# A change to a kernel

A Trainium2 kernel in raw Bass. Each change is traced through the code before it is run; then its result is given, and at the end why.

## The inputs

From the reference program:

~~~python
D_MODEL = 1024
BATCH = 1
SEQ = 256
DEPTH = 2
GRID_W = 64
CTX_LEN = 256
N_EVEN = (DEPTH + 1) // 2
N_ODD = DEPTH // 2
EPS = 1e-6
ROPE_HEAD_DIM = 64
ROPE_FREQS = ROPE_HEAD_DIM // 4
ROPE_BASE = 10000.0
SC_WIDTH = D_MODEL // 2
DA_HEADS = 4
DA_HEAD_DIM = ROPE_HEAD_DIM
DA_V_DIM = 2 * DA_HEAD_DIM
DA_QK_WIDTH = DA_HEADS * 2 * DA_HEAD_DIM
DA_WIDTH = DA_HEADS * DA_V_DIM
Q_BLOCK = 128
EVEN_SPLITS = (SC_WIDTH, 2 * SC_WIDTH, 3 * SC_WIDTH, 3 * SC_WIDTH + DA_QK_WIDTH, 3 * SC_WIDTH + 2 * DA_QK_WIDTH)
EVEN_IN = 3 * SC_WIDTH + 2 * DA_QK_WIDTH + DA_WIDTH
EVEN_OUT = SC_WIDTH + DA_WIDTH
POOL_WINDOWS = (2, 4, 8, 16)
POOL_RADII = tuple(w // 2 for w in POOL_WINDOWS)
POOL_GROUPS = 4
POOL_WIDTH = D_MODEL // 2
POOL_GROUP_DIM = POOL_WIDTH // POOL_GROUPS
RET_HEADS = 4
RET_QK_DIM = ROPE_HEAD_DIM
RET_V_DIM = 2 * RET_QK_DIM
RET_QK_WIDTH = RET_HEADS * RET_QK_DIM
RET_WIDTH = RET_HEADS * RET_V_DIM
RET_CHUNK = 128
ODD_OUT = POOL_WIDTH + RET_WIDTH
CHUNK = 64
def setup_inputs(seed=0):
    out = dict(first_inputs(seed))
    for name, value in second_inputs(seed + 1).items():
        if name != "x":
            out[name + "_2"] = value
    return out
def setup_inputs(seed=0):
    import zlib
    import numpy as np
    out = dict(_drawn_inputs(seed))
    spreads = {}
    factors = {'da_q_norm': 8.0,
     'da_k_norm': 8.0,
     'da_lq1': 8.0,
     'da_lk1': 8.0,
     'da_lq2': 8.0,
     'da_lk2': 8.0,
     'da_subln_g': 5.304,
     'pool_scale': 5.709,
     'ret_gn_g': 8.0,
     'ffn_conv_b': 8.0,
     'gdn_norm_w_2': 8.0,
     'hgrn_lb_logits_2': 8.0,
     'hgrn_norm_w_2': 8.0,
     'gla_w_gk2_2': 3.185,
     'gla_b_gk_2': 8.0,
     'gla_norm_w_2': 22.282}
    for name, (base, spread) in spreads.items():
        noise = np.random.default_rng([zlib.crc32(name.encode()), seed]).standard_normal(out[name].shape)
        drawn = base * np.exp(spread * noise) if base else spread * noise
        out[name] = __import__('jax').numpy.asarray(drawn.astype(out[name].dtype))
    for name, factor in factors.items():
        out[name] = (out[name] * factor).astype(out[name].dtype)
    return out
~~~

## The kernel

This version passes the check below. Parts that the changes do not touch are left out, as marked.

~~~python
import math
from contextlib import ExitStack, contextmanager
import numpy as np
import concourse.bass as bass
from concourse import mybir
from concourse.alu_op_type import AluOpType as ALU
F32 = mybir.dt.float32
F32R = mybir.dt.float32r
U32 = mybir.dt.uint32
ACT = mybir.ActivationFunctionType
AX_X = mybir.AxisListType.X
P = 128
D = 1024
KC = D // P
T = 256
# ... lines 16 to 22 left out
SLOTS = 4
AHEAD = SLOTS - 1
PARTS = (8, 8, 6)
BANKS = 4
# ... lines 27 to 30 left out
HG = 8
# ... lines 32 to 44 left out
class Signal:
# ... lines 46 to 52 left out
    def inc(self, by=1):
        self._of("sent")[1] += by
        return self.sem, by
    def sent(self):
        return self.sem, self._value("sent") + self.ahead
    def due(self, who, n=1):
        self._of(who)[1] += n
        return self.sem, self._value(who) + self.ahead
    def free(self, who, n=1):
        self._of(who)[1] += n
        return self.sem, self._value(who)
    def seen(self, who, back=0):
        return self.sem, self._value(who) + self.ahead - back
@contextmanager
def repeat(eng, trips, *counts):
    with eng.Fori(0, trips) as i:
        for s, who, per in counts:
            t = s._of(who)
            t[0], t[1], t[2], t[3] = t[0] + t[1], 0, i, per
        yield i
    for s, who, per in counts:
        t = s._of(who)
        assert t[1] == per, (who, t, per)
        t[0], t[1], t[2] = t[0] + per * trips, 0, None
def build(nc, a, out, stop=None):
    with ExitStack() as ctx:
# ... lines 79 to 83 left out
        def signal(name, ahead=0):
            s = Signal(ctx.enter_context(nc.semaphore(name)), ahead)
            signals.append(s)
            return s
# ... lines 88 to 90 left out
        X = sb("X", [P, KC, 2 * T])
        M = sb("M", [P, KC, T])
        R = sb("R", [P, 8, 512])
        W = sb("W", [P, 8, 512])
        VC, NV = vector_columns()
        vec = sb("vec", [P, NV])
        ident, ones, halves, swap = (sb(n, [P, P]) for n in ("ident", "ones", "halves", "swap"))
# ... lines 98 to 107 left out
        small = sb("small", [P, 160])
        eps = sb("eps", [P, 2])
        credit = sb("credit", [P, 16])
        with nc.sbuf_tensor("Pj", [P, 24, 2 * T], F32) as Pj:
# ... lines 112 to 119 left out
        P2 = Pj[:, :, :].rearrange("p c (a t) -> p (c a) t", a=2)
# ... lines 121 to 125 left out
        gb = psum("gb", [P, BANKS, 512])
        mb = psum("mb", [P, 3, 512])
        sbank = psum("sbank", [P, 512])
# ... lines 129 to 141 left out
        gemm_out = signal("gemm_out")
        gemm_taken = signal("gemm_taken", BANKS)
        dve_step = signal("dve_step")
        act_step = signal("act_step")
        stored = signal("stored")
        silu_c_ready = signal("silu_c_ready")
        mod_turned = signal("mod_turned")
        mod_ready = signal("mod_ready")
        sq_ready = signal("sq_ready")
# ... lines 151 to 156 stand in the diff
        centred = signal("centred")
        normed = signal("normed")
        affine = signal("affine")
# ... lines 160 to 166 stand in the diff
        gn_sum = signal("gn_sum")
        gn_rs = signal("gn_rs")
        gn_y = signal("gn_y")
        gn_hi = signal("gn_hi")
# ... lines 171 to 211 left out
        def _(sp):
            sp.dma_start(vec[:, :], a["vec"]).then_inc(*vec_in.inc(16))
            start = 0
            for name, n, kind in plan:
                down = name.startswith("down")
                src = a[name]
                def load(chunk, part, slot, after):
# ... lines 219 to 222 left out
                    sp.dma_start(raw[:, slot, 0:blocks, :].rearrange("p k n -> p (k n)"),
                                 of[:, part * KC * P:(part * KC + blocks) * P]).then_inc(loaded[slot].sem, 16)
# ... lines 225 to 232 left out
                if start == 0:
                    sp.dma_start(X[:, :, :], a["x"]).then_inc(*x_in.inc(16))
                with sp.Fori(0, (n - peel) // per) as i:
                    for u in range(per):
                        g, t = start + peel + u - SLOTS, peel + u
                        by, first = used(g)
# ... lines 239 to 241 left out
        def _(pool):
# ... lines 243 to 247 left out
            nc.gpsimd.memset(ones[:, :], 1.0).then_inc(*const_made.inc())
# ... lines 249 to 252 left out
            def load(t, u):
                pool.dma_start(mod_ring[u], a["mod_later"][bass.ds(t, 1)].rearrange("a p n -> p (a n)")).then_inc(mod_loaded[u].sem, 16)
# ... lines 255 to 279 left out
        def split_hi(act, slot):
# ... lines 281 to 283 left out
            act.wait_ge(*gemm_out.seen("act"))
            nc.scalar.activation(w_hi[:, slot], raw[:, slot], ACT.Identity).then_inc(*hi_ready.inc())
# ... lines 286 to 298 left out
        act_counts = ((hi_ready, "sent", BANKS), *((loaded[s], "act", 16) for s in range(SLOTS)), (gemm_out, "act", BANKS),
                      (gemm_taken, "act", BANKS))
        dve_counts = ((lo_ready, "sent", BANKS), (hi_ready, "dve", BANKS), (gemm_out, "dve", BANKS), (gemm_taken, "dve", BANKS))
        def act_tile(act, tiles=1, wait=False):
            for _ in range(tiles):
                split_hi(act, ahead["act"].next())
                here = gemm_out.due("act")
            if wait:
                act.wait_ge(*here)
        def dve_tile(dve, tiles=1):
# ... lines 309 to 320 left out
        def pe_group(pe, first, n, ready):
            for u in range(first, first + AHEAD):
                pe.wait_ge(*lo_ready.due("pe"))
                pe.wait_ge(*gemm_taken.free("pe"))
            for k in range(KC):
                ready(k)
                for u in range(first, first + AHEAD):
                    last = pe_block(gb[:, u % BANKS, 0:n], u % SLOTS, k, Xs[:, k, 0:n], Xs[:, KC + k, 0:n], k == 0, k == KC - 1)
                    if k == KC - 1:
                        last.then_inc(*gemm_out.inc())
        def pe_features(pe, tiles, n, ready=None):
            def tile(u):
                pe.wait_ge(*lo_ready.due("pe"))
                pe.wait_ge(*gemm_taken.free("pe"))
                for k in range(KC):
                    last = pe_block(gb[:, u % BANKS, 0:n], u % SLOTS, k, Xs[:, k, 0:n], Xs[:, KC + k, 0:n], k == 0, k == KC - 1)
                last.then_inc(*gemm_out.inc())
# ... lines 338 to 343 left out
                with repeat(pe, (tiles - peel) // SLOTS, (gemm_out, "sent", SLOTS), (gemm_taken, "pe", SLOTS), (lo_ready, "pe", SLOTS)):
                    for u in range(SLOTS):
                        tile(u)
        def pe_tokens(pe, tiles, n):
            with repeat(pe, tiles // SLOTS, (gemm_out, "sent", SLOTS), (gemm_taken, "pe", SLOTS), (lo_ready, "pe", SLOTS)):
                for u in range(0, SLOTS, 2):
                    pe.wait_ge(*lo_ready.due("pe", 2))
                    pe.wait_ge(*gemm_taken.free("pe", 2))
                    per = n // P // 2
                    for t in range(n // P):
                        to = gb[:, u + t // per, (t % per) * T:(t % per + 1) * T].rearrange("p (a c) -> p a c", a=2)
                        cols = slice(t * P, (t + 1) * P)
                        for k in range(KC):
                            h, l = w_hi[:, u:u + 2, k, :], w_lo[:, u:u + 2, k, :]
                            nc.tensor.matmul(to, Xs[:, k, cols], h, start=k == 0, stop=False)
# ... lines 359 to 378 stand in the diff
                pe.wait_ge(*gemm_taken.free("pe"))
# ... lines 380 to 390 stand in the diff
                    loaded[s].due("pe", 16 * runs[0] // SLOTS)
            for m in range(KC):
                pe.wait_ge(*gemm_taken.free("pe"))
                for part, blocks in enumerate(PARTS):
                    slot = (3 * m + part) % SLOTS
                    pe.wait_ge(*(lo_ready.due("pe") if split else loaded[slot].due("pe", 16)))
                    for b in range(blocks):
                        k = KC * part + b
                        if m == 0:
                            pe.wait_ge(*gemm_taken.seen("pe", 2 * FC + 1 - 2 * (k + 1)))
                        to = gb[:, m % BANKS, 0:n]
                        if split:
                            last = pe_block(to, slot, b, hid[:, 0, k, :], hid[:, 1, k, :], k == 0, k == FC - 1)
# ... lines 404 to 413 stand in the diff
            if table["now"] != name:
                nc.scalar.preload_act_table_set(name)
                table["now"] = name
        LN_EXP, SILU = "natural_log_exp_and_others", "silu_and_others"
        def act_squares(act, n, tiles):
            use_table(LN_EXP)
# ... lines 420 to 431 stand in the diff
                act.wait_ge(*normed.due("act"))
                for s in range(n // T):
                    t = normed_tile(m, n)[:, s * T:(s + 1) * T]
                    affine_of = dict(bias=modv[:, layer, 24 * norm + m, s:s + 1], scale=modA[:, layer, norm, m, s:s + 1])
                    if n == T:
                        nc.scalar.activation(Xs[:, m, 0:T], t, ACT.Identity, **affine_of)
                    last = nc.scalar.activation(t, t, ACT.Identity, **affine_of)
                last.then_inc(*affine.inc())
# ... lines 440 to 447 stand in the diff
                    dve.wait_ge(*h_ready.sent())
                nc.vector.tensor_tensor(normed_tile(m, n)[:, 0:n], X[:, m, 0:n], W[:, 3, 0:n], ALU.mult).then_inc(*normed.inc())
            norm(0)
            norm(1)
            for m in range(KC):
                if m + 2 < KC:
                    norm(m + 2)
                dve.wait_ge(*affine.due("dve"))
                if n == T:
                    nc.vector.tensor_tensor(Xs[:, KC + m, 0:T], work[:, m, :], Xs[:, m, 0:T], ALU.subtract).then_inc(*h_ready.inc())
                else:
                    dve_split(dve, normed_tile(m, n)[:, 0:n], m, n, h_ready)
        def pe_h(pe):
            def ready(k):
                pe.wait_ge(*h_ready.due("pe"))
            return ready
        def link(dve, ins):
            ins.then_inc(*dve_step.inc())
            dve.wait_ge(*dve_step.sent())
# ... lines 467 to 469 left out
        def dve_ln(dve, split=True):
            dve.wait_ge(*mean_done.due("dve"))
            nc.vector.tensor_scalar(W[:, 2, T:2 * T], mb[:, 2, 0:T], 1.0 / D, None, ALU.mult).then_inc(*mean_kept.inc())
            dve.wait_ge(*mean_kept.sent())
            def centre(m):
                nc.vector.tensor_tensor(work[:, m, :], X[:, m, 0:T], W[:, 2, T:2 * T], ALU.subtract).then_inc(*centred.inc())
            def norm(m):
                dve.wait_ge(*centred.due("dve"))
# ... lines 478 to 484 stand in the diff
            norm(0)
            norm(1)
            for m in range(KC):
                if m + 3 < KC:
                    centre(m + 3)
                if m + 2 < KC:
                    norm(m + 2)
                dve.wait_ge(*affine.due("dve"))
                if split:
                    nc.vector.tensor_tensor(Xs[:, KC + m, 0:T], X[:, m, 0:T], Xs[:, m, 0:T], ALU.subtract).then_inc(*h_ready.inc())
        def act_ln(act, which, i, split=True):
            mean_done.due("act")
            act.wait_ge(*mean_kept.due("act"))
            nc.scalar.activation(W[:, 2, 0:T], W[:, 2, T:2 * T], ACT.Square).then_inc(*mean_squared.inc())
            act.wait_ge(*moments.due("act"))
            alink(act, nc.scalar.activation(W[:, 3, 0:T], W[:, 3, 0:T], ACT.Ln, bias=eps[:, 1:2]))
            nc.scalar.activation(W[:, 3, T:2 * T], W[:, 3, 0:T], ACT.Exp, scale=-0.5).then_inc(*rstd_ready.inc())
            for m in range(KC):
                act.wait_ge(*normed.due("act"))
                gain = dict(bias=vcol(f"{which}_b", KC * i + m), scale=vcol(f"{which}_g", KC * i + m))
# ... lines 505 to 515 stand in the diff
                if layer is None:
                    last = nc.vector.scalar_tensor_tensor(out=X[:, m, 0:T], in0=X[:, m, 0:T], scalar=DN_ALPHA,
                                                          in1=gb[:, m % BANKS, 0:T], op0=ALU.mult, op1=ALU.add)
                else:
                    for s in range(n // T):
                        cols = slice(s * T, (s + 1) * T)
                        last = nc.vector.scalar_tensor_tensor(out=X[:, m, cols], in0=gb[:, m % BANKS, cols],
                                                              scalar=modv[:, layer, part * KC + m, s:s + 1],
                                                              in1=X[:, m, cols], op0=ALU.mult, op1=ALU.add)
# ... lines 525 to 531 stand in the diff
            def pair(i):
                for u in range(2):
                    j = i * 2 + u
                    ab, bb = gb[:, 2 * u, 0:n], gb[:, 2 * u + 1, 0:n]
                    here = gemm_out.due("dve")
                    if conv:
                        dve.wait_ge(*here)
                        at = lambda c: vec[:, bass.ds(i * 2 + (u + c), 1)] if not isinstance(i, int) else vec[:, j + c:j + c + 1]
                        tap = [at(VC["ffn_conv"] + 66 * layer + 22 * t) for t in range(3)]
                        t = W[:, 6 + u, 0:n]
                        t3, a3 = (z.rearrange("p (s t) -> p s t", t=T) for z in (t, ab))
                        link(dve, nc.vector.tensor_scalar(t, ab, tap[1], at(VC["ffn_conv_b"] + 22 * layer), ALU.mult, ALU.add))
                        link(dve, nc.vector.scalar_tensor_tensor(out=t3[:, :, 1:T], in0=a3[:, :, 0:T - 1], scalar=tap[0],
                                                                 in1=t3[:, :, 1:T], op0=ALU.mult, op1=ALU.add))
                        nc.vector.scalar_tensor_tensor(out=t3[:, :, 0:T - 1], in0=a3[:, :, 1:T], scalar=tap[2],
                                                       in1=t3[:, :, 0:T - 1], op0=ALU.mult, op1=ALU.add).then_inc(*conv_done.inc())
                    dve_tile(dve, 1 if conv else 2)
                    dve.wait_ge(*gemm_out.due("dve"))
# ... lines 550 to 561 left out
            steps = 2 * ((2 if conv else 0) + (2 if split else 0))
            last = 0 if split else 1
            with repeat(dve, FC // 2 - last, *dve_counts, (gemm_taken, "sent", 4), (silu_done, "dve", 2),
                        *(((dve_step, "sent", steps),) if steps else ()), *(((conv_done, "sent", 2),) if conv else ())) as i:
# ... lines 566 to 569 left out
        def act_ffn(act, layer, n, split=True):
            conv = layer is not None
            use_table(SILU)
            def pair():
                for u in range(2):
# ... lines 575 to 583 stand in the diff
                pair()
            ahead["act"].skip(4 * (FC // 2 - last - 1))
            if last:
                pair()
        def act_keep(act, chunks, to, src, func=ACT.Identity):
            if func == ACT.Silu:
                use_table(SILU)
            with repeat(act, chunks // BANKS, *act_counts, (gemm_taken, "sent", BANKS)) as i:
                for u in range(BANKS):
                    act_tile(act, 1, wait=True)
# ... lines 594 to 596 left out
        def act_keep_tokens(act, tiles, n, to):
            per = n // P // 2
            with repeat(act, tiles // BANKS, *act_counts, (gemm_taken, "sent", BANKS)) as i:
                for u in range(0, BANKS, 2):
                    act_tile(act, 2, wait=True)
                    gemm_taken.due("act", 2)
                    for b in range(2):
                        nc.scalar.activation(to(i * 2 + u // 2)[:, b * per:(b + 1) * per, :],
                                             gb[:, u + b, 0:per * T].rearrange("p (t n) -> p t n", n=T), ACT.Identity).then_inc(*gemm_taken.inc())
# ... lines 606 to 621 left out
        def gn_act(act, srcs, scale, ys=None, out=0, parts=1):
            use_table(LN_EXP)
            def squares(i):
                nc.scalar.activation(squares_of(i, srcs[i]), srcs[i], ACT.Square, scale=scale ** 0.5).then_inc(*gn_sq.inc())
            def root(i, n):
# ... lines 627 to 630 left out
                nc.scalar.activation(W[:, 6 + i % 2, 0:n], W[:, 6 + i % 2, 0:n], ACT.Exp, scale=-0.5).then_inc(*gn_rs.inc())
            def hi(i):
                act.wait_ge(*gn_y.due("act"))
                nc.scalar.activation(gn_rows(i, ys[i], out), ys[i], ACT.Identity).then_inc(*gn_hi.inc())
# ... lines 635 to 661 left out
        def gn_dve_out(dve, items, parts=1, out=0):
            n = 2 * T // parts
            def gated(i):
# ... lines 665 to 668 left out
                for q in range(len(gains)):
                    at = slice(q, q + 1) if len(gains) > 1 else slice(0, 2)
                    nc.vector.scalar_tensor_tensor(out=gate[:, at], in0=src[:, at], scalar=gains[q], in1=gate[:, at],
                                                   op0=ALU.mult, op1=ALU.mult).then_inc(*dve_step.inc())
            def apply(i):
                src, gains, gate = items[i]
                gn_root(dve, i, n)
                dve.wait_ge(*dve_step.sent())
# ... lines 677 to 697 left out
        def gn_out_act(act, items, scale, out=0, parts=1):
            gn_act(act, [z[0] for z in items], scale, [z[0] if z[2] is None else z[2] for z in items], out, parts)
        def rope_pe(pe, src, i, wait):
            wait()
            pe.wait_ge(*roped.free("pe"))
            nc.tensor.matmul(free_banks[i % 2][:, 0:T], swap[:, :], src[:, 0:T], start=True, stop=True).then_inc(*turned.inc())
        def rope_dve(dve, src, i):
            dve.wait_ge(*turned.due("dve"))
            dve.wait_ge(*roped.sent())
            nc.vector.tensor_tensor(W[:, 2, 0:T], src[:, 0:T], rope_cos[:, :], ALU.mult).then_inc(*dve_step.inc())
            link(dve, nc.vector.tensor_tensor(W[:, 2, T:2 * T], free_banks[i % 2][:, 0:T], rope_sin[:, :], ALU.mult))
            nc.vector.tensor_tensor(src[:, 0:T], W[:, 2, 0:T], W[:, 2, T:2 * T], ALU.add).then_inc(*roped.inc())
        mod_row = Pflat[0:2, 0:MOD_TILES * P]
        def pe_mod(pe):
            pe.wait_ge(*silu_c_ready.due("pe"))
            with repeat(pe, MOD_TILES // SLOTS, (gemm_out, "sent", SLOTS), (gemm_taken, "pe", SLOTS),
                        *((loaded[s], "pe", 16) for s in range(SLOTS))):
                for u in range(SLOTS):
                    pe.wait_ge(*loaded[u].due("pe", 16))
                    pe.wait_ge(*gemm_taken.free("pe"))
                    for k in range(KC):
                        last = nc.tensor.matmul(gb[0:2, u, 0:P], silu_c[:, k, :], raw[:, u, k, :], start=k == 0, stop=k == KC - 1)
                    last.then_inc(*gemm_out.inc())
            pe.wait_ge(*consts_rest.due("pe", 16 * len(FIRST_CONSTS)))
            pe.wait_ge(*gemm_taken.seen("pe"))
# ... lines 723 to 725 left out
        def act_mod(act):
            use_table(SILU)
            act.wait_ge(*vec_in.due("act", 16))
            nc.scalar.activation(silu_c[:, :, :].rearrange("p k s -> p (k s)"), vcol("c", 0, 16), ACT.Silu).then_inc(*silu_c_ready.inc())
# ... lines 730 to 732 left out
            with repeat(act, MOD_TILES // BANKS, (gemm_out, "act", BANKS), (gemm_taken, "act", BANKS), (gemm_taken, "sent", BANKS)) as i:
                for u in range(BANKS):
                    act.wait_ge(*gemm_out.due("act"))
                    gemm_taken.due("act")
                    nc.scalar.activation(row[:, bass.ds(i * BANKS + u, 1), :], gb[0:2, u, 0:P], ACT.Identity).then_inc(*gemm_taken.inc())
            act.wait_ge(*c_rows_in.due("act", 16))
            nc.scalar.activation(M[:, :, :], M[:, :, :], ACT.Silu).then_inc(*c_rows_ready.inc())
        def mod_scale(layer, norm):
            g = vcol(f"norm{norm + 1}_g", KC * layer, KC).unsqueeze(2).broadcast_to([P, KC, 2])
            scale = modv[:, layer, 8 * (3 * norm + 1):8 * (3 * norm + 2), :]
# ... lines 743 to 751 left out
        def dve_mod_tile(dve, layer, chunk, u):
            dve.wait_ge(*mod_loaded[u].due("dve", 16))
            at = slice(chunk, chunk + 1) if isinstance(chunk, int) else bass.ds(chunk, 1)
            sums = small[:, 80 + 2 * u:82 + 2 * u]
            product = W[:, 2:4, :].rearrange("p c t -> p (c t)")
            for s in range(2):
                last = nc.vector.tensor_tensor_reduce(mod_ring[u] if s else product, mod_ring[u], c_rows[:, s, :], 1.0, 0.0, ALU.mult, ALU.add,
                                                      sums[:, s:s + 1])
                link(dve, last)
            b = vec[:, VC["mod_b"] + 48 * layer:VC["mod_b"] + 48 * layer + 48]
            nc.vector.tensor_tensor(modv[:, layer, at, :], sums.unsqueeze(1), b[:, at].unsqueeze(2).broadcast_to([P, 1, 2]),
                                    ALU.add).then_inc(*mod_used.inc())
# ... lines 764 to 775 left out
        def pe_even(pe):
            pe.wait_ge(*lam_prod.due("pe"))
            nc.tensor.matmul(mb[:, 2, 0:2], ones[0:64, :], small[0:64, 0:2], start=True, stop=True).then_inc(*lam_sum.inc())
# ... lines 779 to 783 left out
            pe.wait_ge(*roped.seen("pe"))
# ... lines 785 to 794 left out
            for u, (h, b) in enumerate(UNITS):
# ... lines 796 to 802 left out
                if b == 0:
                    pe.wait_ge(*head_kept.free("pe"))
# ... lines 805 to 811 left out
            def ready(k):
                pe.wait_ge(*(mix_ready.due("pe") if k < 4 else gn_applied.due("pe")))
            pe_out(pe, 2 * T, ready, warm=7)
        def act_even(act):
            use_table(LN_EXP)
            act.wait_ge(*lam_sum.due("act"))
            nc.scalar.activation(small[:, 2:4], mb[:, 2, 0:2], ACT.Exp).then_inc(*lam_exp.inc())
# ... lines 819 to 845 left out
        def dve_even(dve):
# ... lines 847 to 861 left out
            for c in range(4):
# ... lines 863 to 865 left out
                tap = [vcol("sc_conv", 4 * t + c) for t in range(3)]
# ... lines 867 to 904 left out
        def pe_odd(pe):
# ... lines 906 to 925 left out
            for i in range(4):
                pe.wait_ge(*roped.free("pe"))
# ... lines 928 to 937 left out
            pe.wait_ge(*roped.seen("pe"))
            pe.wait_ge(*act_a.due("pe"))
            def score(h):
                rows = slice(64 * (h % 2), 64 * (h % 2) + 64)
                if h >= 2:
                    pe.wait_ge(*mixed.seen("pe"))
# ... lines 944 to 949 left out
            for h in range(HR):
                pe.wait_ge(*mixed.due("pe"))
                pe.wait_ge(*head_kept.free("pe"))
# ... lines 953 to 959 left out
            def ready(k):
# ... lines 961 to 965 left out
        def act_odd(act):
            alink(act, nc.scalar.activation(small[:, 48:56], vcol("decay", 0, 8), ACT.Exp))
            nc.scalar.activation(lg, small[:, 48:56], ACT.Identity, scale=-1.0).then_inc(*act_step.inc())
            for i in range(4):
                n = T if i < 2 else 2 * T
                act_tile(act, 1, wait=True)
                gemm_taken.due("act")
                nc.scalar.activation(Pj[:, i, 0:n], gb[:, i, 0:n], ACT.Identity).then_inc(*gemm_taken.inc())
# ... lines 974 to 976 left out
            for i in range(4):
                act_tile(act, 1, wait=True)
                gemm_taken.due("act")
                nc.scalar.activation(Pj[:, 10 + i, 0:T], gb[:, i, 0:T], ACT.Silu).then_inc(*gemm_taken.inc())
            nc.scalar.activation(small[:, 158:159], eps[:, 0:1], ACT.Identity).then_inc(*kept.inc())
            act.wait_ge(*pe_a.due("act"))
            nc.scalar.activation(pooled, gb[:, 0:2, :].rearrange("p c (g t) -> p (c g) t", g=2), ACT.Identity).then_inc(*act_a.inc())
# ... lines 984 to 990 left out
            for h in range(HR):
# ... lines 992 to 994 left out
                nc.scalar.activation(wb, bwd, ACT.Exp, scale=lg[:, 4 + h:5 + h]).then_inc(*decay_exp.inc())
            decay_used.due("act")
            for h in range(HR):
                act.wait_ge(*head_out.due("act"))
                nc.scalar.activation(M[:, 4 + h, :], mb[:, h % 2, 0:T], ACT.Identity).then_inc(*head_kept.inc())
# ... lines 1000 to 1002 left out
        def dve_odd(dve):
# ... lines 1004 to 1009 left out
            for h in range(HR):
                dve.wait_ge(*decay_exp.due("dve"))
                for z, mask in ((wf, fwd_mask), (wb, bwd_mask)):
                    nc.vector.tensor_tensor(z[:, 0, :], z[:, 0, :], mask, ALU.mult).then_inc(*dve_step.inc())
                dve.wait_ge(*dve_step.sent())
                nc.vector.tensor_tensor(Pj[:, 14 + 2 * h:16 + 2 * h, :], wf, wb, ALU.add).then_inc(*decay_used.inc())
# ... lines 1016 to 1051 left out
        def pe_gdn(pe, i, ready):
# ... lines 1053 to 1063 left out
            pe.wait_ge(*gemm_taken.seen("pe"))
# ... lines 1065 to 1148 left out
            for g in range(4):
                if g % 2 == 0:
                    pe.wait_ge(*act_a.due("pe"))
                bank = gb[:, 2 + g, :] if g < 2 else mb[:, g - 2, :]
# ... lines 1153 to 1158 left out
            gn_pe(pe, HG // 2, ones)
            pe_out(pe, T, lambda k: None if k % 2 else pe.wait_ge(*gn_applied.due("pe")), layer_norm=True)
        inv_base = {"pe": 0}
        def head_items(mixer):
            gain = {"gdn0": vcol("gdn_norm", 0), "gdn1": vcol("gdn_norm", 1), "hgrn": vcol("hgrn_norm")}[mixer]
# ... lines 1164 to 1176 stand in the diff
            alink(act, nc.scalar.activation(small[:, 158:159], eps[:, 0:1], ACT.Identity))
            use_table(LN_EXP)
            act.wait_ge(*pe_a.due("act"))
            act.wait_ge(*dve_a.due("act"))
            alink(act, nc.scalar.activation(ln_t, soft, ACT.Exp, scale=-1.0))
            alink(act, nc.scalar.activation(ln_t, ln_t, ACT.Ln, bias=ones[:, 0:1]))
            nc.scalar.activation(e_small[:, 0, :], vcol("a_log", 8 * i, 8), ACT.Exp)
            nc.scalar.activation(beta, sbank[:, 0:32].rearrange("p (a c) -> p a c", a=2)[:, :, 0:8], ACT.Exp, scale=-1.0).then_inc(*act_a.inc())
# ... lines 1185 to 1187 left out
            nc.scalar.activation(y_small[:, 1, :], sbank[:, 72:80], ACT.Exp)
            nc.scalar.activation(G_tok, sbank[:, 64:80].rearrange("p (a c) -> p a c", a=2), ACT.Identity).then_inc(*act_a.inc())
# ... lines 1190 to 1193 left out
            for h in range(HG):
                act.wait_ge(*pe_a.due("act"))
                if h == 0:
                    act.wait_ge(*mixed.due("act", HG))
# ... lines 1198 to 1200 left out
            for n in range(4 * LEVELS):
                act.wait_ge(*inv_y.due("act"))
                nc.scalar.activation(prod[n % 2], gb[:, n % 2, :], ACT.Identity).then_inc(*inv_y_kept.inc())
            for c, to, bank in ((0, v_new[0], gb), (1, state, mb), (2, v_new[1], gb)):
                for g in range(2):
                    act.wait_ge(*pe_a.due("act"))
                    nc.scalar.activation(to[:, 4 * g:4 * g + 4, :], bank[:, g, :].rearrange("p (h t) -> p h t", h=4), ACT.Identity).then_inc(*act_a.inc())
            for g in range(4):
                act.wait_ge(*pe_a.due("act"))
                bank = gb[:, 2 + g, :] if g < 2 else mb[:, g - 2, :]
                nc.scalar.activation(M[:, 2 * g:2 * g + 2, :], bank.rearrange("p (h t) -> p h t", h=2), ACT.Identity).then_inc(*act_step.inc())
            act.wait_ge(*act_step.sent())
# ... lines 1213 to 1227 stand in the diff
                    nc.vector.scalar_tensor_tensor(out=t[:, 3:T], in0=a[:, 0:T - 3], scalar=tap[0], in1=t[:, 3:T],
                                                   op0=ALU.mult, op1=ALU.add).then_inc(*gemm_taken.inc())
                    nc.vector.memset(small[:, 150 + u:151 + u], 0.0).then_inc(*conv_done.inc())
                    dve_tile(dve)
                dve_tile(dve)
                gemm_out.due("dve")
# ... lines 1234 to 1236 left out
            ba = sbank[:, 0:32].rearrange("p (a c) -> p a c", a=2)
            dt = vcol("dt_bias", 8 * i, 8).unsqueeze(1).broadcast_to([P, 2, 8])
            link(dve, nc.vector.tensor_tensor(y_small, ba[:, :, 8:16], dt, ALU.add))
# ... lines 1240 to 1242 left out
            nc.vector.scalar_tensor_tensor(out=g_tok, in0=soft, scalar=-1.0, in1=e_small[:, 0:1, :].broadcast_to([P, 2, 8]),
                                           op0=ALU.mult, op1=ALU.mult).then_inc(*dve_step.inc())
# ... lines 1245 to 1254 left out
            nc.vector.tensor_tensor(beta_g, beta[:, 1, :], y_small[:, 1, :], ALU.mult).then_inc(*dve_step.inc())
            nc.vector.tensor_tensor(q_dec, q_dec, P2[:, 0:HG, P:T], ALU.mult).then_inc(*dve_step.inc())
# ... lines 1257 to 1279 left out
            for l in range(LEVELS):
                for g in range(4):
# ... lines 1282 to 1289 left out
                    nc.vector.copy_predicated(pair(inv_T), mask[0], mb[:, g % 2, :].rearrange("p (j t) -> p j t", j=4)).then_inc(*inv_done.inc())
# ... lines 1291 to 1294 left out
            nc.vector.memset(small[:, 154:155], 0.0).then_inc(*dve_a.inc())
# ... lines 1296 to 1321 left out
        def pe_gla_core(pe, z):
# ... lines 1323 to 1355 left out
            pe_out(pe, T, lambda k: None if k % 2 else pe.wait_ge(*gn_applied.due("pe")), layer_norm=True)
        def act_gla_core(act, z):
            n = z.heads * T
            act.wait_ge(*pe_a.due("act"))
            nc.scalar.activation(z.G, gbf[:, 0:n], ACT.Identity, scale=1.0 / 16 if z.name == "gla" else 1.0).then_inc(*act_a.inc())
# ... lines 1361 to 1363 left out
            for c in range(4):
                act.wait_ge(*pe_a.due("act"))
                nc.scalar.activation(M[:, 2 * c:2 * c + 2, :], gb[:, c, :].rearrange("p (a t) -> p a t", a=2), ACT.Identity).then_inc(*act_step.inc())
# ... lines 1367 to 1370 left out
        def dve_gla_core(dve, z):
            n, scale = z.heads * T, P ** -0.5
# ... lines 1373 to 1380 left out
            nc.vector.memset(Hflat[:, 0:4096], 0.0).then_inc(*dve_step.inc())
            nc.vector.memset(Rflat[:, 0:z.heads * 384], 0.0).then_inc(*dve_step.inc())
            differences(0)
            dve.wait_ge(*dve_step.sent())
# ... lines 1385 to 1411 left out
        def pe_hgrn(pe, ready):
# ... lines 1413 to 1416 left out
            pe.wait_ge(*gemm_taken.seen("pe"))
# ... lines 1418 to 1426 left out
        def act_hgrn(act):
            z = hgrn_
            act.wait_ge(*dve_a.due("act"))
            nc.scalar.activation(small[:, 0:32], small[:, 0:32], ACT.Exp).then_inc(*act_a.inc())
            for c in range(KC):
                act_tile(act, 1, wait=True)
                gemm_taken.due("act")
                nc.scalar.activation(z.k[:, c, :], gb[:, c % BANKS, 0:T], ACT.Exp, scale=-1.0).then_inc(*gemm_taken.inc())
# ... lines 1435 to 1441 left out
            nc.scalar.activation(z.lf.rearrange("p t n -> p (t n)"), gbf, ACT.Identity).then_inc(*act_a.inc())
            act_gla_core(act, z)
        def dve_hgrn(dve):
# ... lines 1445 to 1462 left out
            dve.wait_ge(*gemm_taken.seen("dve"))
# ... lines 1464 to 1467 left out
            for h in range(HG):
                nc.vector.tensor_scalar(e[:, h, :], z.k[:, h, :], small[:, 56 + h:57 + h], small[:, 48 + h:49 + h], ALU.mult, ALU.add).then_inc(*dve_step.inc())
            dve.wait_ge(*dve_step.sent())
# ... lines 1471 to 1478 left out
        def pe_gla(pe, ready):
# ... lines 1480 to 1492 left out
            pe.wait_ge(*gemm_taken.seen("pe"))
            pe_gla_core(pe, z)
        def act_gla(act):
# ... lines 1496 to 1499 left out
            nc.scalar.activation(gk_T[0:16, :], sbank[0:16, 0:T], ACT.Identity).then_inc(*act_a.inc())
# ... lines 1501 to 1506 left out
            nc.scalar.activation(z.lf, z.lf, ACT.Ln, bias=ones[:, 0:1]).then_inc(*act_a.inc())
# ... lines 1508 to 1526 left out
        def _(pe):
            pe.wait_ge(*const_made.due("pe", 3))
            pe_mod(pe)
            for m in range(KC):
                pe_sum(pe, m, 2 * T)
            if "ev_in" in names:
                pe_even(pe)
            if "up0" in names:
                pe_ffn(pe, 2 * T, False, 2 * T, warm=12)
            if "od_in" in names:
                pe_odd(pe)
            if "up1" in names:
                pe_ffn(pe, T, True, 0)
            for i, mixer in second:
# ... lines 1541 to 1547 stand in the diff
            act.wait_ge(*const_made.due("act", 3))
            act_begin(act)
            use_table(LN_EXP)
            act.wait_ge(*x_in.due("act", 16))
            for m in range(KC):
# ... lines 1553 to 1559 stand in the diff
                act.wait_ge(*mod_ready.due("act"))
                act_rms(act, 0, 1, 2 * T)
            if "up0" in names:
                act_ffn(act, 0, 2 * T, split=False)
# ... lines 1564 to 1568 left out
                act_rms(act, 1, 0, 2 * T)
# ... lines 1570 to 1587 left out
            if stop is None:
# ... lines 1589 to 1592 left out
        def _(dve):
            dve.wait_ge(*vec_in.due("dve", 16))
            dve.wait_ge(*x_in.due("dve", 16))
            dve.wait_ge(*consts_rest.due("dve", 16 * len(FIRST_CONSTS)))
            nc.vector.tensor_tensor(small[0:64, 0:2], vec[0:64, VC["lam"]:VC["lam"] + 4:2], vec[0:64, VC["lam"] + 1:VC["lam"] + 4:2],
# ... lines 1598 to 1607 stand in the diff
                dve_ffn(dve, 0, 2 * T, split=False)
# ... lines 1609 to 1621 stand in the diff
                dve_residual(dve, 1, 5, T, 3)
                dve.wait_ge(*gemm_taken.seen("dve"))
                for m in range(KC):
                    dve_split(dve, X[:, m, 0:T], m, T, h_ready)
# ... lines 1626 to 1636 stand in the diff
    halves = ((i[:, None] // 64) == (i[None, :] // 64)).astype(np.float32)
    swap = np.zeros((P, P), np.float32)
    for d in range(P):
        if d % 32 < 16:
# ... lines 1641 to 1647 left out
    tri = np.concatenate([(i[:, None] <= i[None, :]), np.ones((P, P), bool)], 1).astype(np.float32)
# ... lines 1649 to 1672 left out
def lay_out(v):
# ... lines 1674 to 1710 left out
    vec = {
# ... lines 1712 to 1717 left out
        "gdn_conv": np.concatenate([taps(v["gdn_conv_w_2"][i]) for i in range(2)], 1),
# ... lines 1719 to 1738 left out
~~~

## The check

Each version is built for the chip and then run in the instruction-level simulator with its race detector on. The run must end, and the outputs must be finite and agree with the reference within bounds. A version can fail by a data race, a semaphore race, a deadlock, NaN or inf, wrong values, a read of memory that it has not written, or a refusal by the build. The simulator fills memory that was never written with NaN and refuses most reads of bytes that still belong to an earlier tile.

## Change 1, to the kernel above

~~~diff
--- before.py
+++ after.py
@@ -151,6 +151,9 @@
         sum_done = signal("sum_done", 2)
         rstd_ready = signal("rstd_ready")
         moments = signal("moments")
+        x_added = signal("x_added")
+        sq_added = signal("sq_added")
+        sums_kept = signal("sums_kept")
         mean_done = signal("mean_done")
         mean_kept = signal("mean_kept")
         mean_squared = signal("mean_squared")
@@ -160,7 +163,7 @@
         h_ready = signal("h_ready")
         conv_done = signal("conv_done")
         silu_done = signal("silu_done")
-        conv_kept = signal("conv_kept", 3)
+        tap_done = signal("tap_done")
         kept = signal("kept")
         gn_src = signal("gn_src")
         gn_sq = signal("gn_sq")
@@ -359,20 +362,28 @@
                             nc.tensor.matmul(to, Xs[:, KC + k, cols], h, start=False, stop=False)
                             last = nc.tensor.matmul(to, Xs[:, k, cols], l, start=False, stop=k == KC - 1)
                     last.then_inc(*gemm_out.inc(2))
+        x_sum = W[:, 4, 0:T]
+        def sq_sum(n):
+            return W[:, 5, 0:n]
+        def squares_at(m, n):
+            return W[:, m % 2, 0:n]
         def pe_sum(pe, m, n):
             pe.wait_ge(*sq_ready.due("pe"))
             nc.tensor.matmul(sbank[:, 0:n], ones[:, :], W[:, m % 2, 0:n], start=m == 0, stop=m == KC - 1).then_inc(*sum_done.inc())
-        def pe_stats(pe, m, n, layer_norm, since):
+        def pe_stats(pe, n, layer_norm):
+            pe.wait_ge(*sums_kept.due("pe"))
             if layer_norm:
-                pe.wait_ge(*gemm_taken.seen("pe", since))
-                mean = nc.tensor.matmul(mb[:, 2, 0:T], ones[:, :], X[:, m, 0:T], start=m == 0, stop=m == KC - 1)
-                if m == KC - 1:
-                    mean.then_inc(*mean_done.inc())
-            pe_sum(pe, m, n)
+                nc.tensor.matmul(mb[:, 2, 0:T], ones[:, :], x_sum, start=True, stop=False)
+            nc.tensor.matmul(sbank[:, 0:n], ones[:, :], sq_sum(n), start=True, stop=False)
+            if layer_norm:
+                pe.wait_ge(*gemm_taken.seen("pe"))
+                nc.tensor.matmul(mb[:, 2, 0:T], ones[:, :], X[:, KC - 1, 0:T], start=False, stop=True).then_inc(*mean_done.inc())
+            pe.wait_ge(*sq_ready.due("pe", KC))
+            nc.tensor.matmul(sbank[:, 0:n], ones[:, :], squares_at(KC - 1, n), start=False, stop=True).then_inc(*sum_done.inc())
         def pe_warm(pe, n):
             for _ in range(n):
                 nc.tensor.matmul(mb[:, 0, :], ones[:, :], vec[:, 0:512], start=True, stop=True)
-        def pe_out(pe, n, ready, layer_norm=False, warm=6):
+        def pe_out(pe, n, ready, layer_norm=False, warm=5):
             pe_group(pe, 0, n, ready)
             for m in range(AHEAD, KC):
                 pe.wait_ge(*lo_ready.due("pe"))
@@ -380,11 +391,9 @@
                 for k in range(KC):
                     last = pe_block(gb[:, m % BANKS, 0:n], m % SLOTS, k, Xs[:, k, 0:n], Xs[:, KC + k, 0:n], k == 0, k == KC - 1)
                 last.then_inc(*gemm_out.inc())
-                for done in {4: (0, 1), 5: (2, 3), 6: (4, 5), 7: (6,)}.get(m, ()):
-                    pe_stats(pe, done, n, layer_norm, m - done)
-            pe_stats(pe, KC - 1, n, layer_norm, 0)
+            pe_stats(pe, n, layer_norm)
             pe_warm(pe, warm)
-        def pe_ffn(pe, n, split, stats, layer_norm=False, warm=6):
+        def pe_ffn(pe, n, split, stats, layer_norm=False, warm=5):
             pe_features(pe, 2 * FC, n, pe_h(pe))
             if not split:
                 for s in range(SLOTS):
@@ -404,10 +413,8 @@
                         else:
                             last = nc.tensor.matmul(to, raw[:, slot, b, :], Pj[:, k, 0:n], start=k == 0, stop=k == FC - 1)
                     last.then_inc(*gemm_out.inc())
-                if m and stats:
-                    pe_stats(pe, m - 1, stats, layer_norm, 1)
             if stats:
-                pe_stats(pe, KC - 1, stats, layer_norm, 0)
+                pe_stats(pe, stats, layer_norm)
                 pe_warm(pe, warm)
         table = {"now": None}
         def use_table(name):
@@ -420,12 +427,14 @@
             for m in range(KC):
                 act_tile(act, tiles) if tiles > 0 else gemm_out.due("act", -tiles)
                 act.wait_ge(*gemm_taken.due("act"))
-                act.wait_ge(*sum_done.free("act"))
-                nc.scalar.activation(W[:, m % 2, 0:n], X[:, m, 0:n], ACT.Square, scale=1 / 32).then_inc(*sq_ready.inc())
+                if m > 2:
+                    act.wait_ge(*sq_added.due("act"))
+                nc.scalar.activation(squares_at(m, n) if m else sq_sum(n), X[:, m, 0:n], ACT.Square, scale=1 / 32).then_inc(*sq_ready.inc())
+            sq_added.due("act")
         def normed_tile(m, n):
             return W[:, 4 + m % 4, :] if n > T else work[:, m, :]
-        def act_rms(act, layer, norm, n):
-            act.wait_ge(*sum_done.due("act_sum", KC))
+        def act_rms(act, layer, norm, n, sums=1):
+            act.wait_ge(*sum_done.due("act_sum", sums))
             alink(act, nc.scalar.activation(W[:, 2, 0:n], sbank[:, 0:n], ACT.Ln, bias=eps[:, 0:1]))
             nc.scalar.activation(W[:, 3, 0:n], W[:, 2, 0:n], ACT.Exp, scale=-0.5).then_inc(*rstd_ready.inc())
             for m in range(KC):
@@ -440,8 +449,10 @@
         def dve_split(dve, src, k, n, sig):
             link(dve, nc.vector.tensor_copy(Xs[:, k, 0:n], src))
             nc.vector.tensor_tensor(Xs[:, KC + k, 0:n], src, Xs[:, k, 0:n], ALU.subtract).then_inc(*sig.inc())
-        def dve_rms(dve, n):
-            sum_done.due("dve_sum", KC)
+        def dve_rms(dve, n, first=False):
+            sum_done.due("dve_sum", KC if first else 1)
+            if first:
+                sq_ready.due("dve", KC)
             dve.wait_ge(*rstd_ready.due("dve"))
             def norm(m):
                 if m >= 4 and n > T:
@@ -478,7 +489,7 @@
                 nc.vector.tensor_tensor(work[:, m, :], work[:, m, :], W[:, 3, T:2 * T], ALU.mult).then_inc(*normed.inc())
             for m in range(3):
                 centre(m)
-            dve.wait_ge(*sum_done.due("dve_sum", KC))
+            dve.wait_ge(*sum_done.due("dve_sum"))
             dve.wait_ge(*mean_squared.due("dve"))
             nc.vector.tensor_tensor(W[:, 3, 0:T], sbank[:, 0:T], W[:, 2, 0:T], ALU.subtract).then_inc(*moments.inc())
             dve.wait_ge(*rstd_ready.due("dve"))
@@ -505,11 +516,29 @@
                 if split:
                     nc.scalar.activation(Xs[:, m, 0:T], work[:, m, :], ACT.Identity, **gain)
                 nc.scalar.activation(X[:, m, 0:T], work[:, m, :], ACT.Identity, **gain).then_inc(*affine.inc())
-        def dve_residual(dve, layer, part, n, tiles, beside=None):
+        def dve_sums(dve, m, n, layer_norm):
+            sq_ready.due("dve")
+            if m == 0 or m == KC - 1:
+                return
+            dve.wait_ge(*gemm_taken.sent())
+            if layer_norm:
+                if m > 1:
+                    dve.wait_ge(*x_added.sent())
+                nc.vector.tensor_tensor(x_sum, X[:, 0, 0:T] if m == 1 else x_sum, X[:, m, 0:T], ALU.add).then_inc(*x_added.inc())
+            if m > 1:
+                dve.wait_ge(*sq_added.sent())
+            dve.wait_ge(*sq_ready.seen("dve"))
+            nc.vector.tensor_tensor(sq_sum(n), sq_sum(n), squares_at(m, n), ALU.add).then_inc(*sq_added.inc())
+            if m == KC - 2:
+                dve.wait_ge(*sq_added.sent())
+                if layer_norm:
+                    dve.wait_ge(*x_added.sent())
+                nc.vector.memset(small[:, 156:157], 0.0).then_inc(*sums_kept.inc())
+        def dve_residual(dve, layer, part, n, tiles, beside=None, stats=0):
             for m in range(KC):
                 if beside:
                     beside(m)
-                if tiles > 0:
+                if tiles > 0 and (tiles > 1 or m == 0):
                     dve_tile(dve, max(tiles - 1, 1))
                 dve.wait_ge(*gemm_out.due("dve", abs(tiles)))
                 gemm_taken.due("dve")
@@ -525,7 +554,9 @@
                         if s + 1 < n // T:
                             last.then_inc(*dve_step.inc())
                 last.then_inc(*gemm_taken.inc())
-                if tiles > 1:
+                if stats:
+                    dve_sums(dve, m, stats, layer is None)
+                if tiles > 1 or tiles == 1 and m < KC - 1:
                     dve_tile(dve)
         def dve_ffn(dve, layer, n, split=True):
             conv = layer is not None
@@ -575,9 +606,12 @@
                     act_tile(act, 1, wait=not conv)
                     if conv:
                         act.wait_ge(*conv_done.due("act"))
+                    else:
+                        act_tile(act, 1)
                     src = W[:, 6 + u, 0:n] if conv else gb[:, 2 * u, 0:n]
                     nc.scalar.activation(W[:, 4 + u, 0:n], src, ACT.Silu).then_inc(*silu_done.inc())
-                    act_tile(act, 1)
+                    if conv:
+                        act_tile(act, 1)
                     gemm_taken.due("act", 2)
             last = 0 if split else 1
             with repeat(act, FC // 2 - last, *act_counts, (silu_done, "sent", 2), *(((conv_done, "act", 2),) if conv else ())):
@@ -1164,13 +1198,19 @@
             return [(M[:, h:h + 2, :], [gain], P2[:, 24 + h:26 + h, :]) for h in range(0, HG, 2)]
         def act_gdn(act, i):
             use_table(SILU)
-            with repeat(act, HG, *act_counts, (conv_kept, "sent", 3), (conv_done, "act", 3), (gemm_taken, "sent", 1)) as r:
+            with repeat(act, HG, *act_counts, (tap_done, "sent", 3), (conv_done, "act", 3), (gemm_taken, "sent", 1)) as r:
+                def silu(u):
+                    act.wait_ge(*conv_done.due("act"))
+                    nc.scalar.activation(P2[:, bass.ds(r * 3 + u, 1), :], W[:, 4 + u, 0:T], ACT.Silu)
                 for u in range(3):
-                    act_tile(act)
+                    act_tile(act, 1, wait=True)
                     gemm_taken.due("act")
-                    act.wait_ge(*conv_done.due("act"))
-                    nc.scalar.activation(P2[:, bass.ds(r * 3 + u, 1), :], W[:, 4 + u, 0:T], ACT.Silu).then_inc(*conv_kept.inc())
+                    tap = vec[:, bass.ds(r * 3 + (u + VC["gdn_conv"] + 96 * i + 72), 1)]
+                    nc.scalar.activation(W[:, 4 + u, 0:T], gb[:, u, 0:T], ACT.Identity, scale=tap).then_inc(*tap_done.inc())
+                    if u:
+                        silu(u - 1)
                 act_tile(act, 1, wait=True)
+                silu(2)
                 gemm_taken.due("act")
                 nc.scalar.activation(P2[:, bass.ds(r + 3 * HG, 1), :], gb[:, 3, 0:T], ACT.Silu).then_inc(*gemm_taken.inc())
             ahead["act"].skip(28)
@@ -1213,15 +1253,14 @@
             gn_out_act(act, head_items(f"gdn{i}"), 1.0 / P)
             dve_a.due("act", 13)
         def dve_gdn(dve, i):
-            with repeat(dve, HG, *dve_counts, (conv_done, "sent", 3), (gemm_taken, "sent", 3), (conv_kept, "dve", 3),
-                        (dve_step, "sent", 9)) as r:
+            with repeat(dve, HG, *dve_counts, (conv_done, "sent", 3), (gemm_taken, "sent", 3), (tap_done, "dve", 3),
+                        (dve_step, "sent", 6)) as r:
                 for u in range(3):
                     a, t = gb[:, u, 0:T], W[:, 4 + u, 0:T]
                     tap = [vec[:, bass.ds(r * 3 + (u + VC["gdn_conv"] + 96 * i + 24 * k), 1)] for k in range(4)]
-                    dve.wait_ge(*gemm_out.due("dve"))
+                    gemm_out.due("dve")
                     gemm_taken.due("dve")
-                    dve.wait_ge(*conv_kept.free("dve"))
-                    link(dve, nc.vector.tensor_scalar(t, a, tap[3], None, ALU.mult))
+                    dve.wait_ge(*tap_done.due("dve"))
                     for k in (2, 1):
                         link(dve, nc.vector.scalar_tensor_tensor(out=t[:, 3 - k:T], in0=a[:, 0:T - 3 + k], scalar=tap[k], in1=t[:, 3 - k:T],
                                                                  op0=ALU.mult, op1=ALU.add))
@@ -1541,7 +1580,7 @@
                 if f"{mixer}_in" in names:
                     {"hgrn": pe_hgrn, "gla": pe_gla}.get(mixer, lambda e, r: pe_gdn(e, i // 3, r))(pe, pe_h(pe))
                 if f"up_2_{i}" in names:
-                    pe_ffn(pe, T, True, T, layer_norm=True, warm=6 if i < 3 else 0)
+                    pe_ffn(pe, T, True, T, layer_norm=True, warm=5 if i < 3 else 0)
         @block.scalar
         def _(act):
             act_mod(act)
@@ -1553,7 +1592,7 @@
                 act.wait_ge(*sum_done.free("act"))
                 nc.scalar.activation(W[:, m % 2, :], X[:, m, :], ACT.Square, scale=1 / 32).then_inc(*sq_ready.inc())
             act.wait_ge(*mod_ready.due("act"))
-            act_rms(act, 0, 0, 2 * T)
+            act_rms(act, 0, 0, 2 * T, sums=KC)
             if "ev_in" in names:
                 act_even(act)
                 act_squares(act, 2 * T, 1)
@@ -1598,10 +1637,10 @@
                                     ALU.mult).then_inc(*lam_prod.inc())
             dve_mod(dve)
             dve_begin(dve)
-            dve_rms(dve, 2 * T)
+            dve_rms(dve, 2 * T, first=True)
             if "ev_in" in names:
                 dve_even(dve)
-                dve_residual(dve, 0, 2, 2 * T, 1, lambda m: dve_mod_tile(dve, 0, 40 + m, m % 4))
+                dve_residual(dve, 0, 2, 2 * T, 1, lambda m: dve_mod_tile(dve, 0, 40 + m, m % 4), stats=2 * T)
                 dve_mod_done(dve, 0, ())
                 dve_rms(dve, 2 * T)
             if "up0" in names:
@@ -1609,13 +1648,13 @@
                 def beside(m):
                     for t in range(6 * m, 6 * m + 6):
                         dve_mod_tile(dve, 1, t, t % 4)
-                dve_residual(dve, 0, 5, 2 * T, -3, beside)
+                dve_residual(dve, 0, 5, 2 * T, -3, beside, stats=2 * T)
                 dve_mod_done(dve, 1, (0, 1))
                 dve_begin(dve)
                 dve_rms(dve, 2 * T)
             if "od_in" in names:
                 dve_odd(dve)
-                dve_residual(dve, 1, 2, T, 1)
+                dve_residual(dve, 1, 2, T, 1, stats=T)
                 dve_rms(dve, T)
             if "up1" in names:
                 dve_ffn(dve, 1, T)
@@ -1626,11 +1665,11 @@
             for i, mixer in second:
                 if f"{mixer}_in" in names:
                     {"hgrn": dve_hgrn, "gla": dve_gla}.get(mixer, lambda e: dve_gdn(e, i // 3))(dve)
-                    dve_residual(dve, None, 0, T, 1)
+                    dve_residual(dve, None, 0, T, 1, stats=T)
                     dve_ln(dve)
                 if f"up_2_{i}" in names:
                     dve_ffn(dve, None, T)
-                    dve_residual(dve, None, 0, T, 3)
+                    dve_residual(dve, None, 0, T, 3, stats=T)
                     dve_ln(dve, split=i < 3)
 def shape_tables():
     i = np.arange(P)
~~~

### Trace

1. Hunks in order.
- Signals `x_added`, `sq_added`, `sums_kept` and `tap_done` appear; `conv_kept` goes.
- `x_sum` is `W[:,4]`, `sq_sum` is `W[:,5]`, and `squares_at` is `W[:,m%2]`. `pe_stats` becomes one call writing `mb` bank 2 and `sbank`. `pe_out` and `pe_ffn` drop per-m stats, and warm becomes 5.
- `act_squares` waits on `sq_added` when m > 2. `act_rms` takes `sums`, `dve_rms` takes `first`, and `dve_ln` counts one sum.
- `dve_sums` is new. `dve_residual` gains `stats` and moves `dve_tile` for tiles == 1.
- `act_ffn` moves the second `act_tile` ahead of Silu when there is no conv.
- `act_gdn` does tap 3 into `W[:,4+u]` and delays its silu. `dve_gdn` waits on `tap_done`, with 6 steps.
- Callers pass `stats`, `sums=KC` and `first=True`.

2. Does `conv_kept`'s removal leave `W[:,4+u]` unguarded? ACT now writes it, and next trip it does so after its own silu, which waited on `conv_done` for that u. DVE's three tap updates wait on `tap_done`, and each is linked before the next. The tap column is `24*3 = 72`, which matches. The scale is a [P,1] SBUF column read by ACT, which is legal, and Identity sits in every table set.

3. gdn counts. `tap_done` is sent 3 and due 3; `conv_done` is due through silu(0), silu(1), silu(2), so 3; `dve_step` is 2 links times 3, so 6. All match the `repeat` tuples.

4. Could gdn stall? In trip r, ACT at u=0 splits tile 4r+3, then waits for gemm 4r. DVE at u=0 needs `tap_done` 1, then makes lo for 4r+3. ACT's fourth `act_tile` waits for gemm 4r+3, whose hi and lo exist from u=0. silu(2) needs DVE u=2, which needs lo for 4r+4, whose hi came at ACT u=1. No cycle. ACT and DVE also read the same bank `gb[:,u]` one after the other, through `tap_done`.

5. Squares ring. ACT m=0 writes `W[:,5]`, m=1 `W[:,1]`, m=2 `W[:,0]`. m=3 reuses `W[:,1]` after `sq_added` 1, the m=1 add; m=7 waits for 5, the m=5 add. Five waits plus the closing `sq_added.due("act")` make 6, and DVE sends at m=1..6, also 6. m=7's square stays for PE, which waits on `sq_ready.due("pe", KC)`. The ring closes.

6. `sums_kept` is sent by the memset at m=6, after waits on `sq_added.sent()` and `x_added.sent()`. Both of those have DVE as their only sender, so "sent" names the right number there. PE's partial mean covers tiles 0..6, and `X[:, KC - 1]` is added after `gemm_taken.seen("pe")`. The arithmetic is right.

7. `dve_residual`, tiles == 1: one `dve_tile` at m=0 and one after each of m=0..6, so 8 as before. For tiles = 3 it is 2 before and 1 after. `act_ffn`'s moved split waits on `gemm_out.seen("act")`, which the preceding `wait=True` already met. Nothing stalls there.

8. A remaining new wait is in `dve_sums`: `dve.wait_ge(*gemm_taken.sent())`. What number is it? `inc` does `self._of("sent")[1] += by`, and `sent` returns `self._value("sent") + self.ahead`. Neither receives an engine, so one tally per signal covers every sender. `gemm_taken` has two senders. ACT sends in `act_mod`, `act_keep`, `act_keep_tokens`, `act_odd`, `act_gdn` and `act_hgrn`; DVE sends in `dve_residual`, `dve_gdn` and the FFN.

9. Which increments are in the tally when the DVE body is traced? The bodies stand in the order pe, act, dve, and `@block.scalar` calls the whole ACT program: `act_mod` through every second-stage mixer. `repeat` folds each loop as `t[0] + per * trips`. So the tally already holds every ACT increment of the whole kernel before the first `dve_sums`. Lines 46-52, holding `_of` and `_value`, are left out, but their visible callers pass only the name.

10. The first use by numbers. The even residual calls `dve_sums` with m=1. The semaphore then physically holds the preload 4, ACT's increments through the even phase, and DVE's own up to m=1. The target holds those and also ACT's later ones: `act_odd` has 4 projections plus 4 gates in its printed lines, `act_gdn` adds `HG` = 8 per gdn call, and `act_hgrn` adds `KC` = 8. The target therefore exceeds the reachable value by at least the odd-phase increments.

11. Can ACT supply them while DVE waits? ACT in `act_squares` at m=2 waits for `gemm_taken.due("act")`, which needs DVE's residual m=2, and DVE is stopped inside m=1. `act_odd` is later still. PE waits on `sums_kept` or on lo tiles, both from DVE. No engine can raise the semaphore, so the wait is never met.

12. Is there a reading where the tally is per engine? If "sent" were reset before the DVE body, the value would count DVE's increments alone, far below the semaphore after ACT's mod tiles. The wait would then pass at once and not order the add that reads `X[:, m]` after the residual wrote it. In the layer-norm calls that add precedes `sq_ready.seen`, and the Trainium skill's Vector engine page says back-to-back same-engine RAW is unsafe without a semaphore. No printed line shows such a reset. Printed code reads this shared signal on DVE through `gemm_taken.seen("dve")`, whose counter `dve_residual` advances by `gemm_taken.due("dve")`.

13. Weighing. The gdn tap move, the ring of squares and the tile counts close. The `gemm_taken.sent()` target is met first, in the even residual at m=1, and holds on every schedule under the printed `inc` and `sent`. The forecast is a hang there; a data race is the lesser alternative if hidden lines separate the tallies.

Verdict before the run: it deadlocks (chance of passing: 10 in 100).

### Result

The version deadlocked.

~~~text
DeadlockException: Deadlock detected!
simulate(): machine quiescent with 6 timeline(s) still parked — deadlock:
  Core 0: DVE waits for ACT, ACT waits for DVE.
  The program has branches, so an instruction said to be still to come may never run.
  Core 0: DVE is stuck at I-15846 (EventSemaphore, just before kernel.py:531): gemm_taken (Sem119) is 46 and must be >= 134. ACT I-12801 (Activation, kernel.py:1007) would add 1, but comes 106 instructions after I-12621, where ACT is stuck; 163 more instructions would add to it.
  Core 0: ACT is stuck at I-12621 (Activation, kernel.py:432): gemm_taken (Sem119) is 46 and must be >= 47. DVE I-15858 (TensorScalarPtr, kernel.py:551) would add 1, but comes 9 instructions after I-15846, where DVE is stuck; 163 more instructions would add to it.
  Core 0: SP is stuck at I-19598 (FusedRegOps, just before kernel.py:226): lo_ready (Sem117) is 29 and must be >= 30. DVE I-15849 (TensorTensor, kernel.py:293) would add 1, but comes 2 instructions after I-15846, where DVE is stuck; 218 more instructions would add to it.
  Core 0: PL is stuck at I-19744 (FusedRegOps, just before kernel.py:257): mod_used (Sem111) is 26 and must be >= 27. DVE I-15855 (TensorTensor, kernel.py:796) would add 1, but comes 7 instructions after I-15846, where DVE is stuck; 53 more instructions would add to it.
  Core 0: PE is stuck at I-2672 (EventSemaphore, just before kernel.py:321): lo_ready (Sem117) is 29 and must be >= 30. DVE I-15849 (TensorTensor, kernel.py:293) would add 1, but comes 2 instructions after I-15846, where DVE is stuck; 218 more instructions would add to it.
~~~

## Trying a fix

Steps 8 to 11 found it: `gemm_taken.sent()` makes DVE require 134 while the semaphore is 46, and ACT needs DVE's next increment for 47. The wait must count increments due so far in DVE's own order; `seen("dve")`, after `gemm_taken.due("dve")`, supplies that.

~~~diff
--- before.py
+++ after.py
@@ -521,5 +521,5 @@
             if m == 0 or m == KC - 1:
                 return
-            dve.wait_ge(*gemm_taken.sent())
+            dve.wait_ge(*gemm_taken.seen("dve"))
             if layer_norm:
                 if m > 1:
~~~

At the stuck call, the "dve" tally should give 46, one below the 47 that ACT awaits for m=2. The wait then also covers the residual write of `X[:, m]`. `x_added`, `sq_added` and `sums_kept` have DVE as sole sender, so their targets stay right. The risks are a "dve" tally that left-out mixer lines advance out of step, and a race in the later phases that the hang hid; the printed ring counts close, so a pass is more likely. Chance of passing: 85 in 100.

The patched version failed with a data race.

~~~text
RaceCondition: Single-core race (core 0)
WRITE(W) without proper synchronization with prior op READ(W) which is Activation instruction #507, but this WRITE is only synchronized with Activation instructions through #506.
Prior Instruction I-13201 : ACT Activation out=[dt.float32@Pj_set:R[Activation_tmp_13199][[12288, 128], [1, 256]]] in=[dt.float32@W_set+2560:[[4096, 128], [1, 256]], 0, 1, 0] func=ActivationFunctionType.Silu 
Current Instruction I-13166 : ACT Activation out=[dt.float32@W_set+2560:[[4096, 128], [1, 256]]] in=[dt.float32@gb_set+512:[[2048, 128], [1, 256]], 0, dt.float32@vec_set:R[Activation_tmp_13164][[741, 128], [1, 1]], 0] func=ActivationFunctionType.Identity  update:S[tap_done]++1
~~~

### A second try, on top of the first

The hang is gone, and a race that it hid now shows. In `act_gdn`, I-13201 is the `Silu` in `silu(1)`, reading `W` at 2560 = 5·512, `W[:, 5]`. I-13166 is the next trip's tap write there at u=1. `silu(1)` (#507) follows the u=2 tap (#506). The last `conv_done` that ACT waited for, in `silu(2)`, answers that tap, so it proves only #506; next trip's `silu(0)` wait comes after the u=1 write. Step 2 wrongly trusted silu's earlier wait. Dropping `conv_kept` set this off. A repair must make each tap write wait for the previous silu of its slot. Restoring the three-slot ring, with ACT as waiter, does this; moving `silu(u - 1)` before the tap would give up the delay.

~~~diff
--- before.py
+++ after.py
@@ -165,4 +165,5 @@
         silu_done = signal("silu_done")
         tap_done = signal("tap_done")
+        conv_kept = signal("conv_kept", 3)
         kept = signal("kept")
         gn_src = signal("gn_src")
@@ -1199,12 +1200,14 @@
         def act_gdn(act, i):
             use_table(SILU)
-            with repeat(act, HG, *act_counts, (tap_done, "sent", 3), (conv_done, "act", 3), (gemm_taken, "sent", 1)) as r:
+            with repeat(act, HG, *act_counts, (tap_done, "sent", 3), (conv_done, "act", 3), (gemm_taken, "sent", 1),
+                        (conv_kept, "sent", 3), (conv_kept, "act", 3)) as r:
                 def silu(u):
                     act.wait_ge(*conv_done.due("act"))
-                    nc.scalar.activation(P2[:, bass.ds(r * 3 + u, 1), :], W[:, 4 + u, 0:T], ACT.Silu)
+                    nc.scalar.activation(P2[:, bass.ds(r * 3 + u, 1), :], W[:, 4 + u, 0:T], ACT.Silu).then_inc(*conv_kept.inc())
                 for u in range(3):
                     act_tile(act, 1, wait=True)
                     gemm_taken.due("act")
                     tap = vec[:, bass.ds(r * 3 + (u + VC["gdn_conv"] + 96 * i + 72), 1)]
+                    act.wait_ge(*conv_kept.free("act"))
                     nc.scalar.activation(W[:, 4 + u, 0:T], gb[:, u, 0:T], ACT.Identity, scale=tap).then_inc(*tap_done.inc())
                     if u:
~~~

With the preload of 3, the wait before tap k of a `gdn` call asks for silu k-3 and nothing later. At u=1 that is the previous trip's `silu(1)`, already issued, so ACT cannot block itself. Sends and waits are both three per trip, as the tuples say. The restored signal costs one semaphore. The remaining risk is another fault in `gdn` or a later phase that this race hid, which left-out lines could decide. Chance of passing: 82 in 100.

The patched version passed the check.

The run confirms both patches together; the patched version was not run on a chip. It cures both faults, keeps the tap on ACT and the delayed `silu`, and adds one semaphore with three waits and three increments per trip. The second cause's "A repair must make each tap write wait" is too wide: `conv_done` waits already order the slots at u=0 and u=2, so only the `conv_kept` wait at u=1 adds ordering that was missing. Moving `silu(u - 1)` before the tap would give up only part of the delay, since that `silu` would still follow the next `act_tile`.

## Why change 1 failed

The deciding rule comes from the code: `inc` and `sent` share one tally that names no engine, so a wait on `sent()` can be met only if no increment already in the tally depends on that wait being passed. Where the waiting engine is the sole sender, the tally holds only increments that stand before the wait. Before the change, no printed DVE line waited on `gemm_taken.sent()`; PE's statistics used `seen("pe")`.

The second rule: issue order on one engine does not show that an earlier compute instruction's read has completed; for the tap write at u=1 here, a wait or an explicit drain must reach back to it. Before the change, DVE's first write of `W[:, 4 + u]` waited on `conv_kept.free("dve")`, which ACT's silu raised. Moving that write to ACT dropped the wait, and at u=1 no other wait reached that silu. The run shows the missing ordering; it does not show whether a chip would give wrong values there.

A chip would hang too in the version before the tries: the ACT increments that DVE wants come after ACT's own wait in program order, and the DVE increment that ACT wants comes after DVE's wait.

The trace in hindsight. Steps 8 to 11 decided the first result, and they hold. Step 9 rested on left-out `_of` and `_value`, and said so. The deadlock settles that doubt and rules out step 12's alternative reading.

Step 2 is incomplete: "next trip it does so after its own silu" gives issue order, and the silu's own `conv_done` wait came before its read. At u=1 nothing waits for that read to complete. Step 13 is wrong for the same reason where it says that the gdn tap move closes. Step 3's counts match, but matching counts do not show that every reuse is ordered. The first try's run reported this race, and the patched version orders it.

To carry over. When a wait uses a signal's total sent count, check which engines increment that signal; if another engine also does and its body is traced earlier, the target can include increments that come only after the wait. When a change moves a write to another engine and drops a signal, check that some wait still reaches the last read of each reused slot.
